# A change to a kernel

A Trainium2 kernel in raw Bass. Each change is traced through the code before it is run; then its result is given, and at the end why.

## The inputs

From the reference program:

~~~python
D_MODEL = 1024
BATCH = 1
SEQ = 512
DEPTH = 2
CHUNK = 64
Q_BLOCK = 128
MIX_WIDTH = D_MODEL
FOX_HEADS = 8
FOX_HEAD_DIM = 64
FOX_WIDTH = FOX_HEADS * FOX_HEAD_DIM
RET_HEADS = 4
RET_HEAD_DIM = 128
RET_WIDTH = RET_HEADS * RET_HEAD_DIM
IN_WIDTH = 3 * FOX_WIDTH + FOX_HEADS + 4 * RET_WIDTH
ROPE_BASE = 10000.0
N_GROUPS = 4
EXPERTS_PER_GROUP = 8
N_EXPERTS = N_GROUPS * EXPERTS_PER_GROUP
TOP_K_INNER = 2
D_EXPERT = D_MODEL // 2
DISPATCH_BLOCK = 128
RMS_EPS = 1e-6
kernel_name = 'hybrid_fox_retnet_hmoe_trunk'
_drawn_inputs = setup_inputs
def setup_inputs(seed: int = 0) -> dict:
    key = jax.random.key(seed)
    ks = jax.random.split(key, 14)
    f32 = jnp.float32
    def nrm(k, shape, scale):
        return jax.random.normal(k, shape, f32) * scale
    return {
        'x': nrm(ks[0], (BATCH, SEQ, D_MODEL), 1.0),
        'norm_mix_w': 1.0 + nrm(ks[1], (DEPTH, D_MODEL), 0.1),
        'w_in': nrm(ks[2], (DEPTH, D_MODEL, IN_WIDTH), D_MODEL ** -0.5),
        'fox_forget_b': jax.random.uniform(ks[3], (DEPTH, FOX_HEADS), f32, 1.0, 3.0),
        'w_out': nrm(ks[4], (DEPTH, MIX_WIDTH, D_MODEL), MIX_WIDTH ** -0.5),
        'norm_ffn_w': 1.0 + nrm(ks[5], (DEPTH, D_MODEL), 0.1),
        'w_router_group': nrm(ks[6], (DEPTH, D_MODEL, N_GROUPS), D_MODEL ** -0.5),
        'b_router_group': nrm(ks[7], (DEPTH, N_GROUPS), 0.01),
        'w_router_expert': nrm(ks[8], (DEPTH, D_MODEL, N_EXPERTS), D_MODEL ** -0.5),
        'b_router_expert': nrm(ks[9], (DEPTH, N_EXPERTS), 0.01),
        'w_expert_gate': nrm(ks[10], (DEPTH, N_EXPERTS, D_MODEL, D_EXPERT), D_MODEL ** -0.5),
        'w_expert_up': nrm(ks[11], (DEPTH, N_EXPERTS, D_MODEL, D_EXPERT), D_MODEL ** -0.5),
        'w_expert_down': nrm(ks[12], (DEPTH, N_EXPERTS, D_EXPERT, D_MODEL), D_EXPERT ** -0.5),
        'norm_final_w': 1.0 + nrm(ks[13], (D_MODEL,), 0.1),
    }
def setup_inputs(seed=0):
    import zlib
    import numpy as np
    out = dict(_drawn_inputs(seed))
    spreads = {}
    factors = {'b_router_group': 3.272}
    for name, (base, spread) in spreads.items():
        noise = np.random.default_rng([zlib.crc32(name.encode()), seed]).standard_normal(out[name].shape)
        drawn = base * np.exp(spread * noise) if base else spread * noise
        out[name] = __import__('jax').numpy.asarray(drawn.astype(out[name].dtype))
    for name, factor in factors.items():
        out[name] = (out[name] * factor).astype(out[name].dtype)
    return out
~~~

## The kernel

This version passes the check below. Parts that the changes do not touch are left out, as marked.

~~~python
import numpy as np
import concourse.bass as bass
from concourse import mybir
from contextlib import ExitStack
F32 = mybir.dt.float32
F32R = mybir.dt.float32r
I16 = mybir.dt.int16
I32 = mybir.dt.int32
ALU = mybir.AluOpType
ACT = mybir.ActivationFunctionType
AX = mybir.AxisListType
P = 128
DEPTH, T, D = 2, 512, 1024
NT = T // P
KC = D // P
# ... lines 16 to 19 left out
NE = NG * EPG
DE = D // 2
# ... lines 22 to 24 left out
SLOTS = 64
# ... lines 26 to 30 left out
NCOL = NE + NMORE
EMPTY = 2 * T
assert T & (T - 1) == 0
EXPERT = 2 * KC * DE + (DE // P) * D
RING = 3
TAIL = NE % RING or RING
SLAB = KC * P
HT0 = 0
# ... lines 39 to 53 left out
PB0 = MX0 + KC * T
# ... lines 55 to 61 left out
YH0 = PB0
XT0 = YH0 + 4 * 512
XG0 = XT0 + 512
OH0 = XG0 + 2 * 512
# ... lines 66 to 88 left out
    at, out = 0, {}
# ... lines 90 to 116 left out
    half = RD // 2
# ... lines 118 to 138 left out
def steps(layer):
# ... lines 140 to 153 left out
    first = 1 + 8 + 3
# ... lines 155 to 171 left out
    last = [("PT", FH - 2), ("PT", FH - 1)]
# ... lines 173 to 195 left out
def banks():
    acc, uses, where = 0, [0] * 8, {}
    for s in STEPS_OF[0] + [("more",)]:
# ... lines 199 to 203 left out
        if kind in ("S", "V", "rv", "xb"):
            if kind == "xb":
                made = {0: [(("xb", 0), 3), (("xb", 1), 6)], 3: [(("xt", 0), 5), (("xt", 1), 7)]}.get(s[1], [])
            elif kind == "S":
                made = [(("S", 2 * s[1] + i, s[2]), 2 + i) for i in range(2)]
            elif kind == "V":
                made = [(("v", "fv", s[1]), 4 + s[1])] if s[2] == 0 else []
            elif s[1] == 0:
                made = [(("v", "rv", t), t) for t in range(NT)]
            else:
                made = []
# ... lines 215 to 251 left out
def trunk_kernel(nc, x, norm_mix_w, w_in, fox_forget_b, w_out, norm_ffn_w, w_router_group, b_router_group,
                 w_router_expert, b_router_expert, w_expert_gate, w_expert_up, w_expert_down, norm_final_w,
                 const, rope, decay, number, out):
    with ExitStack() as ctx:
# ... lines 256 to 259 left out
        rows_dram = nc.dram_tensor("rows", [2 * T, 512], F32, kind="Internal").ap()
        area = sb("area", [P, AREA])
        area_base = nc.sbuf_base - 4 * AREA
        xres = sb("xres", [P, NT, D])
# ... lines 264 to 275 left out
        slot_tok = sb("slot_tok", [P, NCOL])
        slot_w = sb("slot_w", [P, NCOL])
        gcur = sb("gcur", [P, 1], I32)
        tokn = sb("tokn", [P, T], I16)
# ... lines 280 to 283 left out
        def at(start, n, parts=P):
            return area[0:parts, start:start + n]
        def split(name, start, shape):
            return nc.alloc_sbuf_tensor_at(name, [P, *shape], F32R, offset=area_base + 4 * start)
        h_hi = split("h_hi", HT0, [KC, T])
        h_lo = split("h_lo", HT0 + KC * T, [KC, T])
        w_hi = [split(f"w_hi{i}", WS0 + 2 * i * SLAB, [KC, P]) for i in range(CUT)]
        w_lo = [split(f"w_lo{i}", WS0 + (2 * i + 1) * SLAB, [KC, P]) for i in range(CUT)]
        qT = at(QT0, FP * T).rearrange("p (m t) -> p m t", m=FP)
        kT = at(KT0, FP * T).rearrange("p (m t) -> p m t", m=FP)
        forget = split("forget", CA0, [T])
# ... lines 295 to 301 left out
        mix_hi, mix_lo = split("mix_hi", KT0, [KC, T]), split("mix_lo", MX0, [KC, T])
        wo_hi = [split("wo_hi0", HT0, [KC, 512]), split("wo_hi1", QT0, [KC, 512])]
        wo_lo = [split(f"wo_lo{i}", WO0 + i * KC * 512, [KC, 512]) for i in range(2)]
# ... lines 305 to 307 left out
        prob = [at(start, PLEN) for start in (PB0, PB0 + PLEN, PB2, PB3)]
# ... lines 309 to 312 left out
        xn2 = [at(start, D) for start in XN0]
        wexp = [(at(s * EXPERT, 2 * KC * DE).rearrange("p (g c n) -> p g c n", g=2, c=KC),
                 at(s * EXPERT + 2 * KC * DE, (DE // P) * D).rearrange("p (c n) -> p c n", n=D))
                for s in range(RING)]
        xg = [at(start, 512) for start in (XF0, XG0, XG0 + 512)]
        two_rows = [at(XF0 + i * 512, 512) for i in range(2)]
# ... lines 319 to 327 stand in the diff
            n = int(np.prod(shape))
            v = at(free[0], n)
            free[0] += n
# ... lines 331 to 335 left out
        def rt_one_pass(name, *shape):
            start = -(-free[0] // 8) * 8
            free[0] = start + int(np.prod(shape))
            return split(name, start, list(shape))
        chosen = split("chosen", RA0, [NT, NE])
# ... lines 341 to 345 left out
        near, gs = slot_w[:, 0:NE], slot_w[:, NE:NE + NT * NG].rearrange("p (a b) -> p a b", a=NT)
        o1 = slot_tok[:, 0:NE]
# ... lines 348 to 352 left out
        gsum, ed, wden = (rt(NT) for _ in range(3))
# ... lines 354 to 361 left out
        blkno, rmod, colno, morethan = (rt(TOPK * NT) for _ in range(4))
# ... lines 363 to 370 left out
        assert free[0] <= PB0
        bank = [ctx.enter_context(nc.psum_tensor(f"bank{i}", [P, 512], F32)) for i in range(8)]
# ... lines 373 to 393 left out
        s_rstd = sem("rstd_ready")
# ... lines 395 to 410 left out
        s_rows = [sem(f"rows{i}_saved") for i in range(NT)]
# ... lines 412 to 423 left out
        s_w = [[sem(f"slot{s}_{n}_loaded") for n in ("gate", "up", "down")] for s in range(RING)]
# ... lines 425 to 430 left out
        s_yh, s_yl = sem("block_output_hi_ready"), sem("block_output_lo_ready")
        s_oh = sem("slot_one_hot_ready")
        s_sf = [sem(f"spread{i}_done") for i in range(4)]
        s_sa = [sem(f"spread{i}_added") for i in range(4)]
# ... lines 435 to 441 left out
        ov = [{n: sem(f"further{l}_{n}") for n in (
            "idx", "gathered", "weights", "xt_full", "xt", "gate_up", "silu", "hidden", "hx_full", "hx",
            "down", "onehot", "out_hi", "out_lo", "spread", "half_added", "added_half", "added")} for l in range(DEPTH)]
# ... lines 445 to 459 left out
        def gathered(layer, e):
            first = (RING, RING + 1, 2)[e % RING]
            return 16 * (layer * len(range(first, NE, RING)) + (e - first) // RING + 1)
        def block_turned(layer, e):
            return layer * (NE - 2) + e - 1
# ... lines 465 to 471 stand in the diff
            sp.dma_start(kst[:, 0:P], const[:, 0:P]).then_inc(s_x[0], 16)
            def load_x(t):
                sp.dma_start(xres[:, t, :], x[0, t * P:(t + 1) * P, :]).then_inc(s_x[t], 16)
# ... lines 475 to 505 left out
            def down_rows(layer, e):
                return w_expert_down[layer, bass.ds(e, 1), :, :].rearrange("a (b p j) n -> p (a b) (j n)", b=2, p=P)
            def load_rows(layer, e, slot, i):
                weight = (w_expert_gate, w_expert_up)[i]
                sp.dma_start(wexp[slot][0][:, i, :, :].rearrange("p c n -> p (c n)"),
                             weight[layer, e, :, :].rearrange("(p c) n -> p (c n)", p=P)).then_inc(s_w[slot][i], 16)
# ... lines 512 to 517 left out
            for layer in range(DEPTH):
                if layer == 0:
# ... lines 520 to 524 left out
                    sp.dma_start(tokn[:, :], number).then_inc(s_tokn, 16)
                load_slab(layer, RAW)
                if layer > 0:
                    sp.wait_ge(s_yf, layer * NE)
                    sp.dma_start(at(DK0, RH * T), decay).then_inc(s_tables, 16)
                    for i in range(4):
                        sp.wait_ge(s_sf[i], spread_use(layer - 1, NE - 1, NT - 1))
# ... lines 532 to 558 left out
                def refill_gate_up(e):
                    for i, used in enumerate((s_gh, s_gu)):
# ... lines 561 to 572 left out
                for b, landed in enumerate((s_w[(NE - 1) % RING][2], s_last_down)):
# ... lines 574 to 597 left out
            for t in range(NT):
# ... lines 599 to 602 left out
                sp.dma_start(out[0, t * P:(t + 1) * P, :], at(FN0 + t * D, D)).then_inc(s_out, 16)
            sp.wait_ge(s_out, 16 * NT)
        @block.gpsimd
        def _(pool):
            for layer in range(DEPTH):
# ... lines 608 to 655 left out
                with pool.If(n_more > 0):
                    with pool.Fori(0, NOV) as j:
                        with pool.If(n_more > j):
                            nc.gpsimd.tensor_copy(gcur[:, 0:1], gath[:, bass.ds(j + NE, 1)]).then_inc(o["idx"], 1)
# ... lines 660 to 666 left out
            for half in range(2):
                pool.wait_ge(s_sa[half], spread_use(DEPTH - 1, NE - 1, 0))
            pool.wait_ge(s_fw, 16)
            nc.gpsimd.tensor_tensor(at(FN0, D), xres[:, 0, :], at(FW0, D), ALU.mult).then_inc(s_fxw, 1)
            pool.wait_ge(s_fxw, 1)
            pool.wait_ge(s_rstd, DEPTH * NT + 1)
# ... lines 673 to 675 left out
        def _(act):
# ... lines 677 to 681 left out
            def rstd(src, t, junk, sig):
                link(nc.scalar.activation(junk, src, ACT.Square, accum_out=stat[:, t:t + 1]))
                rstd_of_sum(t, sig)
# ... lines 685 to 692 left out
            for t in (1, 3):
                act.dma_start(xres[:, t, :], x[0, t * P:(t + 1) * P, :]).then_inc(s_x[t], 16)
            act.preload_act_table_set("natural_log_exp_and_others")
            for layer in range(DEPTH):
                def split_slab(n, layer=layer):
                    g = layer * NU + n
                    act.wait_ge(s_slab[g % RAW], 16 * (g // RAW + 1))
                    nc.scalar.activation(w_hi[g % CUT][:, :, :], slab[g % RAW], ACT.Copy).then_inc(s_whi, 1)
# ... lines 701 to 706 left out
                for s in STEPS_OF[layer]:
# ... lines 708 to 723 left out
                    elif kind == "rb":
                        b, n = result(s, layer)
                        is_full(act, s, layer)
                        nc.scalar.activation(rows_rstd, bank[b][:, :], ACT.Copy).then_inc(freed[b], 2)
                    elif kind == "ff":
                        if layer == 0:
                            for i, name in enumerate(("lower", "ones")):
                                nc.scalar.activation(sums[:, i, :], k(name), ACT.Copy).then_inc(s_sums, 1)
                            nc.scalar.activation(head[:, :], k("head"), ACT.Copy).then_inc(s_sums, 1)
# ... lines 733 to 740 left out
                    elif s == ("fq", 0):
                        act.wait_ge(s_ffc, layer + 1)
                        act.wait_ge(s_fz0, layer + 1)
                        for i in (0, 64):
                            nc.scalar.activation(forget[i:i + FH, :], negc, ACT.Copy).then_inc(s_fhi, 1)
                    elif kind in ("fv", "rv"):
                        if s[1] == 3:
                            dst = fv if kind == "fv" else rv
                            for t in range(NT):
                                b, n = result(("v", kind, t), layer)
                                is_full(act, ("v", kind, t), layer)
                                act.wait_ge(s_rstd, layer * NT + t + 1)
# ... lines 753 to 786 left out
                    elif kind == "PT":
# ... lines 788 to 790 left out
                        nc.scalar.activation(probT[h % 2][:, tblk(j):tblk(j) + T - P * j], bank[b][:, P * j:T], ACT.Copy
                                             ).then_inc(freed[b], 2)
                    elif kind == "PV" and s[2] == NT - 1:
# ... lines 794 to 796 left out
                        nc.scalar.activation(mixed[:, m, :], bank[b][:, :], ACT.Copy).then_inc(freed[b], 2)
                    elif kind == "ws":
                        half, c = s[1] // 4, 2 * (s[1] % 4)
                        act.wait_ge(s_wo[half], 16 * (layer + 1))
                        nc.scalar.activation(wo_hi[half][:, c:c + 2, :], wo[half][:, c:c + 2, :], ACT.Copy
                                             ).then_inc(s_woh, 1)
                    elif kind == "mh":
# ... lines 804 to 808 left out
                        nc.scalar.activation(mix_hi[:, m, :], mixed[:, m, :], ACT.Copy).then_inc(s_mh, 1)
# ... lines 810 to 825 left out
                    elif kind == "wo" and s[2] == 0:
                        t = s[1]
                        is_taken(act, s, layer)
                        link(nc.scalar.activation(xn2[t][:, 0:512], xres[:, t, 0:512], ACT.Square,
                                                  accum_out=stat[:, 4 + t:5 + t]))
                        nc.scalar.activation(stat[:, 12 + t:13 + t], stat[:, 4 + t:5 + t], ACT.Identity, bias=k("eps"),
                                             scale=1.0 / D)
                    elif kind == "wo":
                        t = s[1]
                        act.wait_ge(s_xmid, layer * NT + t + 1)
                        link(nc.scalar.activation(xn2[t][:, 512:D], xres[:, t, 512:D], ACT.Square,
                                                  accum_out=stat[:, t:t + 1]))
                        link(nc.scalar.activation(stat[:, 8 + t:9 + t], stat[:, t:t + 1], ACT.Ln,
                                                  bias=stat[:, 12 + t:13 + t], scale=1.0 / D))
# ... lines 840 to 842 left out
                        nc.scalar.activation(xn2[t].rearrange("p (h j q) -> p h j q", h=2, j=4),
                                             xres[:, t, :].rearrange("p (q h j) -> p h j q", h=2, j=4), ACT.Copy,
                                             scale=stat[:, 16 + t:17 + t]).then_inc(s_xn2, 1)
                    elif kind == "fT" and s[2] == 0:
                        b, n = result(s, layer)
                        is_full(act, s, layer)
                        nc.scalar.activation(hT2[s[1] % 2], bank[b][:, :].rearrange("p (c t) -> p c t", c=4), ACT.Copy
                                             ).then_inc(freed[b], 2)
                    elif s == ("xb", NT - 1):
                        b, n = result(("xb", 1), layer)
                        is_full(act, ("xb", 1), layer)
                        nc.scalar.activation(two_rows[1], bank[b][:, :], ACT.Copy).then_inc(freed[b], 2)
# ... lines 855 to 868 left out
                def high_part(e, found=3):
                    act.wait_ge(s_yf, layer * NE + e + 1)
                    nc.scalar.activation(y_hi[e % 2][:, :], bank[found][:, :], ACT.Copy, scale=slot_w[:, e:e + 1]
# ... lines 872 to 883 left out
                with act.If(n_more > 0):
                    with act.Fori(0, NOV) as j:
                        with act.If(n_more > j):
# ... lines 887 to 893 stand in the diff
                    for n in range(RAW):
                        split_slab(n, layer + 1)
                high_part(NE - 1)
# ... lines 897 to 903 stand in the diff
            def link(ins):
                chain[0] += 1
                ins.then_inc(s_dve, 1)
                dve.wait_ge(s_dve, chain[0])
            tt, ts, red = nc.vector.tensor_tensor, nc.vector.tensor_scalar, nc.vector.tensor_reduce
# ... lines 909 to 917 left out
            def rows_of(layer, name, c0, c1):
                b, n = result(name, layer)
                is_full(dve, name, layer)
                found = (bank[b] if name == ("table",) else more_bank)[:, 0:c1 - c0]
                ts(gath[:, c0:c1], found, k("off"), None, ALU.add).then_inc(freed[b], 1)
                return ts(slot_tok[:, c0:c1], found, float(EMPTY), None, ALU.add)
# ... lines 924 to 931 left out
            def slot_weights(layer):
                b, n = result(("wtab",), layer)
                is_full(dve, ("wtab",), layer)
                nc.vector.tensor_copy(slot_w[:, 0:NE], bank[b][:, 0:NE]).then_inc(freed[b], 2)
                is_taken(dve, ("wtab",), layer)
                dve.sem_inc(s_wt, 1)
            def choose_first(layer, t):
# ... lines 939 to 942 left out
                link(stt(out=gfi, in0=g_log, scalar=gm, in1=k("g"), op0=ALU.is_equal, op1=ALU.mult))
                link(red(own_group, gfi, AX.X, ALU.min))
                link(ts(pen, k("g"), own_group, NEG, ALU.not_equal, ALU.mult))
                link(tt(near.rearrange("p (g e) -> p g e", g=NG), e_log, each(pen, EPG), ALU.add))
                link(red(top, near, AX.X, ALU.max))
                link(stt(out=other, in0=near, scalar=top, in1=k("x"), op0=ALU.is_equal, op1=ALU.mult))
                link(red(i1, other, AX.X, ALU.min))
                link(ts(o1, k("x"), i1, None, ALU.is_equal))
            def choose_second(layer, t):
# ... lines 952 to 955 left out
                link(stt(out=other, in0=near, scalar=second, in1=k("x"), op0=ALU.is_equal, op1=ALU.mult))
                link(red(i2, other, AX.X, ALU.min))
                stt(out=chosen[:, t, :], in0=k("x"), scalar=i2, in1=o1, op0=ALU.is_equal, op1=ALU.add
                    ).then_inc(s_hot, 1)
                ts(gs[:, t, :], lgt[:, 0:NG], gmax[:, t:t + 1], None, ALU.subtract).then_inc(s_rin, 1)
            def first_rows(layer):
                tt(ed, m2, m1, ALU.subtract).then_inc(s_rin, 1)
                for kth, found in enumerate((in1, in2)):
                    link(tt(a12f[:, kth, :, :], over(k("x"), NT), each(found, NE), ALU.is_equal))
# ... lines 965 to 967 left out
            def route(layer):
                p_rank = picked(0, rank.unsqueeze(1).broadcast_to([P, TOPK, NT, NE]))
                for c in range(TOPK):
                    own = slice(NT * c, NT * (c + 1))
                    tt(hot_slot[:, own, :], over(k("slot"), NT), each(p_rank[:, own], P), ALU.is_equal
# ... lines 973 to 983 left out
            def add_spread(layer, e, t):
                for half in range(2):
                    i = 2 * (t % 2) + half
                    u = spread_use(layer, e, t)
                    if u > 2:
                        dve.wait_ge(s_sa[i], u - 2)
                    dve.wait_ge(s_sf[i], u)
                    xs = xres[:, t, 512 * half:512 * (half + 1)]
                    tt(xs, xs, bank[4 + i][:, :], ALU.add).then_inc(s_sa[i], 1)
            def final_rows(t):
                if t == 1:
                    dve.wait_ge(s_fw, 16)
                dve.wait_ge(s_rstd, DEPTH * NT + t + 1)
                nc.vector.scalar_tensor_tensor(out=at(FN0 + t * D, D), in0=xres[:, t, :], scalar=stat[:, 16 + t:17 + t],
                                               in1=at(FW0, D), op0=ALU.mult, op1=ALU.mult).then_inc(s_fin, 1)
# ... lines 999 to 1022 left out
            for layer in range(DEPTH):
# ... lines 1024 to 1027 left out
                for s in STEPS_OF[layer]:
# ... lines 1029 to 1047 left out
                    elif kind == "ff":
# ... lines 1049 to 1052 left out
                        tt(z, bank[b][0:FH, :], at(PB0 + 3 * T, T, FH), ALU.add).then_inc(freed[b], 1)
# ... lines 1054 to 1057 left out
                        tt(az, z, at(PB0 + 3 * T, T, FH), ALU.max).then_inc(s_fz, 1)
# ... lines 1059 to 1118 left out
                    elif kind == "S":
# ... lines 1120 to 1129 left out
                        for h, row in heads:
# ... lines 1131 to 1136 left out
                            ts(pr, pr, share, None, ALU.mult).then_inc(s_prob, 1)
# ... lines 1138 to 1168 left out
                    elif kind == "wo":
# ... lines 1170 to 1172 left out
                        xs = xres[:, t, 512 * half:512 * (half + 1)]
# ... lines 1174 to 1201 left out
                    elif kind == "rank":
# ... lines 1203 to 1208 left out
                        for e in range(2):
                            ts(hot_two[t][:, SLOTS * e:SLOTS * (e + 1)], k("slot")[:, 0:SLOTS], rank[:, t, e:e + 1],
                               chosen[:, t, e:e + 1].bitcast(F32), ALU.is_equal, ALU.mult).then_inc(s_first_hot, 1)
                first_rows(layer)
                def take_input(e):
                    if e < 2:
                        for h in range(2):
                            b, n = result(("xt", h), layer)
                            is_full(dve, ("xt", h), layer)
                            found = bank[b][:, :].rearrange("p (j s) -> p j s", j=4)[:, :, SLOTS * e:SLOTS * (e + 1)]
                            made = tt(xT[:, :, h, :], found, wbig[:, :, h, :], ALU.mult)
                            if e == 0 or h:
                                made.then_inc(s_xt, 1)
                            else:
                                link(made)
# ... lines 1224 to 1227 left out
                        return
                    dve.wait_ge(s_xtf, block_turned(layer, e))
                    tt(at(XT0, 512), bank[0][:, :], wbig_flat, ALU.mult).then_inc(s_xt, 1)
# ... lines 1231 to 1242 stand in the diff
                    dve.wait_ge(s_gu, g)
                    gated_product().then_inc(s_h, 1)
                    if e == 0:
                        slot_weights(layer)
                    dve.wait_ge(s_hxf, g)
                    nc.vector.tensor_copy(at(HX0, 256), bank[2][:, 0:256]).then_inc(s_hx, 1)
# ... lines 1249 to 1255 stand in the diff
                        for t in range(2):
# ... lines 1257 to 1263 stand in the diff
                    if e:
                        for t in range(2, 4):
                            add_spread(layer, e - 1, t)
# ... lines 1267 to 1270 left out
                for e in range(NE - 2):
                    if e == 3:
                        b, n = result(("more",), layer)
                        rows_of(layer, ("more",), NE, NCOL)
                        link(nc.vector.tensor_copy(slot_w[:, NE:NCOL], more_bank[:, NMORE:2 * NMORE]))
# ... lines 1276 to 1282 left out
                gated_product().then_inc(s_h, 1)
                dve.wait_ge(s_hxf, g)
                nc.vector.tensor_copy(at(HX0, 256), bank[2][:, 0:256]).then_inc(s_hx, 1)
# ... lines 1286 to 1294 stand in the diff
                with dve.If(n_more > 0):
                    with dve.Fori(0, NOV) as j:
                        with dve.If(n_more > j):
                            dve.wait_ge(o["xt_full"], j + 1)
                            tt(at(XT0, 512), bank[0][:, :], wbig_flat, ALU.mult).then_inc(o["xt"], 1)
                            dve.wait_ge(o["silu"], j + 1)
# ... lines 1301 to 1310 stand in the diff
                                    for half in range(2):
                                        xs = xres[:, t, 512 * half:512 * (half + 1)]
                                        last = tt(xs, xs, bank[4 + 2 * (t % 2) + half][:, :], ALU.add)
                                        last.then_inc(o["half_added"], 1)
                                dve.wait_ge(o["half_added"], j * 8 + 4 * (part + 1))
# ... lines 1316 to 1318 left out
                for t in range(NT - 1 if layer + 1 < DEPTH else NT):
                    add_spread(layer, NE - 1, t)
# ... lines 1321 to 1323 left out
        def _(pe):
            mm, tr = nc.tensor.matmul, nc.tensor.transpose
            ident = k("ident")
            def table(o, hot_col, n, ready=None):
                for i in range(TOPK * NT):
                    if ready is not None and i % NT == 0:
                        pe.wait_ge(s_hots, ready + i // NT + 1)
                    last = mm(o[:, 0:n], hot_slot[:, i, :], hot_col[:, i, 0:n], start=(i == 0),
                              stop=(i == TOPK * NT - 1))
                return last
            def weight_table(o, hot_col):
                for i in range(TOPK * NT):
                    last = mm(o, hot_slot[:, i, :].bitcast(F32), hot_col[:, i, :], start=(i == 0),
                              stop=(i == TOPK * NT - 1))
                return last
            def unread(b, *widths):
                for n in widths:
                    mm(bank[b][:, 0:n], ident, kst[:, 0:n], start=True, stop=True)
            def input_turned(layer, t, half):
                if layer == 0:
                    pe.wait_ge(s_x[t], 16 if t else 32)
                else:
                    pe.wait_ge(s_sa[2 * (t % 2) + half], spread_use(layer - 1, NE - 1, t))
                if t >= 2:
                    pe.wait_ge(s_hlo, 4 * turned(layer, t - 2, half))
                for i in range(4):
                    c = 4 * half + i
                    last = tr(bank[2 * (t % 2) + half][:, P * i:P * (i + 1)], xres[:, t, P * c:P * (c + 1)], ident)
                last.then_inc(s_turned, 1)
            def values(layer, kind, part, t):
                name, g = ("v", kind, t), layer * NU + UNITS.index((kind, part))
                b, n = result(name, layer)
                hi, lo = (w[g % CUT][:, :, :].rearrange("p c n -> p (c n)") for w in (w_hi, w_lo))
                for c in range(2):
                    cc, ends = 2 * part + c, slice(512 * c, 512 * (c + 1))
                    x_hi, x_lo = (h[:, cc, P * t:P * (t + 1)] for h in (h_hi, h_lo))
                    mm(bank[b][:, :], x_hi, hi[:, ends], start=(cc == 0), stop=False)
                    mm(bank[b][:, :], x_lo, hi[:, ends], start=False, stop=False)
                    last = mm(bank[b][:, :], x_hi, lo[:, ends], start=False, stop=(cc == KC - 1))
                return last
            for layer in range(DEPTH):
                srow = layer * FH * NT
                for s in STEPS_OF[layer]:
# ... lines 1367 to 1369 left out
                    if kind in ("PV", "lg"):
                        name, first = ("O" if kind == "PV" else kind, s[1]), s[2] == 0
                    elif kind == "xb":
                        name, first = ("xb", 0), s[1] == 0
                    elif kind == "begin":
                        name, first = ("wo", *s[1:]), True
                    elif kind == "wp":
                        name, first = ("wo", *s[1:3]), s[3] == 0
                    else:
                        name, first = s, kind != "wo"
                    if kind not in ("S", "V", "fv", "rv", "T"):
                        b, n = result(name, layer)
                        o = bank[b]
                        if first:
                            may_fill(pe, name, layer)
                    if kind == "T":
                        if layer == 0 or s[1]:
                            input_turned(layer, s[1], s[2])
                        if layer == 0 and s[2] and s[1] in (1, 2):
                            mm(bank[7][:, :], ident, xres[:, 0, 0:512], start=True, stop=True)
                        continue
                    elif kind == "V":
                        t, part = s[1], s[2]
                        if part == 0:
                            may_fill(pe, ("v", "fv", t), layer)
                            if layer:
                                pe.wait_ge(s_sa[t], spread_use(layer - 1, NE - 1, NT - 2 + t // 2))
                        pe.wait_ge(s_wlo, layer * NU + part + 1)
                        if part < 2:
# ... lines 1399 to 1401 left out
                        last = values(layer, "fv", part, t)
# ... lines 1403 to 1416 left out
                    elif kind == "rb":
                        pe.wait_ge(s_rstd, NT * (layer + 1))
# ... lines 1419 to 1434 left out
                    elif kind == "S":
# ... lines 1436 to 1449 left out
                        for h, _, rows in pair:
                            mm(bank[2 + h % 2][:, 0:width], head[rows, h:h + 1].broadcast_to([32 + FH, P]),
                               forget[rows, 0:width], start=False, stop=True).then_inc(full[2 + h % 2], 1)
# ... lines 1453 to 1460 left out
                    elif kind == "PV":
# ... lines 1462 to 1467 left out
                        for i in range(2):
                            h = 2 * m + i
                            last = mm(o[FD * i:FD * (i + 1), P * j:T], fv[:, j, FD * h:FD * (h + 1)],
                                      probT[i][:, tblk(j):tblk(j) + T - P * j], start=(j == 0), stop=(j == NT - 1))
                    elif kind == "RS":
                        r, j = s[1], s[2]
                        pe.wait_ge(s_rot, layer * 2 * RH + RH + r + 1)
                        last = mm(o[:, P * j:T], rk[:, r, P * j:P * (j + 1)], rq[:, r, P * j:T], start=True, stop=True)
                    elif kind == "RV":
# ... lines 1477 to 1480 left out
                        for j in range(NT):
                            last = mm(o[:, P * j:T], rv[:, j, RD * r:RD * (r + 1)],
                                      prob[r % 2][:, tblk(j):tblk(j) + T - P * j], start=(j == 0), stop=(j == NT - 1))
                    elif kind == "RN":
                        pe.wait_ge(s_sq, layer * RH + s[1] + 1)
                        last = mm(o[:, :], k("ones"), tmp[s[1] % 2], start=True, stop=True)
                    elif kind in ("begin", "wp", "wo"):
# ... lines 1488 to 1490 left out
                        for c in chunks[kind] if kind != "wp" else range(2 * s[3], 2 * s[3] + 2):
# ... lines 1492 to 1496 left out
                            mm(o[:, :], m_hi, w_h, start=(c == 0), stop=False)
                            mm(o[:, :], m_hi, w_l, start=False, stop=False)
                            last = mm(o[:, :], m_lo, w_h, start=False, stop=(c == KC - 1))
                    elif kind == "fT":
                        t, half = s[1], s[2]
                        is_taken(pe, ("wo", t, half), layer)
                        for c in range(4):
                            cc = 4 * half + c
                            last = tr(o[:, P * c:P * (c + 1)], xres[:, t, P * cc:P * (cc + 1)], ident)
                    elif kind == "lg":
# ... lines 1507 to 1510 left out
                        for c in range(4):
                            cc = 4 * half + c
                            last = mm(o[:, 0:NG + NE], hT2[t % 2][:, c, :], rtw[:, layer, cc, :],
                                      start=(cc == 0), stop=(cc == KC - 1))
                    elif kind == "rank":
# ... lines 1516 to 1519 left out
                        for u in range(t):
                            mm(o[:, 0:NE], sums[:, 1, :], chosen[:, u, :], start=(u == 0), stop=False)
                        last = mm(o[:, 0:NE], sums[:, 0, :], chosen[:, t, :], start=(t == 0), stop=True)
                    elif kind == "count":
                        for t in range(NT):
                            last = mm(o[:, 0:NE], sums[:, 1, :], chosen[:, t, :], start=(t == 0), stop=(t == NT - 1))
                    elif kind == "xb":
# ... lines 1527 to 1531 left out
                        for half in range(2):
                            to = result(("xb", half), layer)[0]
                            last = mm(bank[to][:, :], hot_two[t], xn2[t][:, 512 * half:512 * (half + 1)],
# ... lines 1535 to 1549 left out
                    if s == ("lg", NT - 1, 1):
                        is_taken(pe, ("wo", NT - 2, 1), layer)
                        unread(0, 512, 512, 512)
# ... lines 1553 to 1569 left out
                        last.then_inc(full[b], 1)
                def input_transpose(e):
                    pe.wait_ge(s_gat[e % 3], gathered(layer, e))
# ... lines 1573 to 1584 stand in the diff
                    pe.wait_ge(s_yl, g)
                    for t in tiles:
                        for half in range(2):
                            u = spread_use(layer, e, t)
# ... lines 1589 to 1594 stand in the diff
                    w = wexp[slot][0]
                    for i in range(2):
                        if before is not None:
                            before(i)
                        for c in range(KC):
                            if parts and i == 0 and c == 4:
                                pe.wait_ge(s_xt, input_part(layer, 0))
                            for half in range(2):
                                last = mm(bank[i][SLOTS * half:SLOTS * (half + 1), 0:256],
# ... lines 1604 to 1612 left out
                def down(slot, into=3, halves=False):
                    w = wexp[slot][1]
                    for c in range(4):
                        if halves and c == 2:
                            pe.wait_ge(s_last_down, 16 * (layer + 1))
                        for half in range(2):
                            last = mm(bank[into][SLOTS * half:SLOTS * (half + 1), :], hx[:, c % 2, c // 2, :],
# ... lines 1620 to 1625 left out
                def expert_gate_up(e):
                    pe.wait_ge(s_xt, input_part(layer, e) - (e == 0))
                    def ahead(part):
                        pe.wait_ge(s_w[e % RING][part], loads(e))
                    gate_up(e % RING, ahead, e == 0).then_inc(s_gu, 1)
                def expert(e):
# ... lines 1632 to 1642 left out
                    if e:
                        spread_block(e - 1, (0, 1))
# ... lines 1645 to 1654 left out
                    if e:
                        spread_block(e - 1, (2, 3))
                def last_expert():
                    hidden_transpose().then_inc(s_hxf, 1)
# ... lines 1659 to 1665 stand in the diff
                        for name in (("count",), ("table",), ("wtab",)):
                            is_taken(pe, name, layer)
                        may_fill(pe, ("more",), layer)
                    expert(e)
                last_expert()
                o = ov[layer]
                pe.wait_ge(s_more, layer + 1)
# ... lines 1673 to 1679 stand in the diff
                            for c in range(4):
                                last = tr(bank[0][:, P * c:P * (c + 1)], xg[0][:, P * c:P * (c + 1)], ident)
                            last.then_inc(o["xt_full"], 1)
# ... lines 1683 to 1687 left out
                            pe.wait_ge(o["hx"], j + 1)
                            down(0, 1).then_inc(o["down"], 1)
                            pe.wait_ge(o["onehot"], j + 1)
# ... lines 1691 to 1711 stand in the diff
    import numpy as _np
    import concourse.bacc as _bacc
    from concourse import mybir as _mybir
# ... lines 1715 to 1717 left out
    for name, a in [(n, _np.ascontiguousarray(inputs[n])) for n in _INS] + list(constants().items()):
        arrays[f"in_{name}_dram"] = a
        args[name] = nc.dram_tensor(f"in_{name}_dram", a.shape, _mybir.dt.from_np(a.dtype), kind="ExternalInput").ap()
    args["out"] = nc.dram_tensor("out_dram", (1, T, D), F32, kind="ExternalOutput").ap()
# ... lines 1722 to 1724 left out
~~~

## The check

Each version is built for the chip and then run in the instruction-level simulator with its race detector on. The run must end, and the outputs must be finite and agree with the reference within bounds. A version can fail by a data race, a semaphore race, a deadlock, NaN or inf, wrong values, a read of memory that it has not written, or a refusal by the build. The simulator fills memory that was never written with NaN and refuses most reads of bytes that still belong to an earlier tile.

## Change 1, to the kernel above

~~~diff
--- before.py
+++ after.py
@@ -319,9 +319,9 @@
         xT = at(XT0, 512).rearrange("p (j h s) -> p j h s", j=4, h=2)
         sg, hh = at(SG0, 256), at(HH0, 256)
         hx = at(HX0, 256).rearrange("p (j h s) -> p j h s", j=2, h=2)
-        y_hi = [split(f"y_hi{i}", YH0 + i * 1024, [512]) for i in range(2)]
-        y_lo = [split(f"y_lo{i}", YH0 + i * 1024 + 512, [512]) for i in range(2)]
-        onehot = [split(f"onehot{i}", OH0 + i * T, [T]) for i in range(2)]
+        y_hi = [split(f"y_hi{i}", start, [512]) for i, start in enumerate((YH0, YH0 + 1024, EXPERT))]
+        y_lo = [split(f"y_lo{i}", start, [512]) for i, start in enumerate((YH0 + 512, YH0 + 1536, EXPERT + 512))]
+        onehot = [split(f"onehot{i}", start, [T]) for i, start in enumerate((OH0, OH0 + T, EXPERT + 1024))]
         negc = at(TA0, T, FH)
         free = [MX0]
         def rt(*shape):
@@ -465,7 +465,7 @@
         def input_part(layer, e):
             return layer * (NE + 1) + e + 2
         def spread_use(layer, e, t):
-            return 2 * (layer * NE + e) + t // 2 + 1
+            return 2 * (layer * (NE - 1) + min(e, NE - 2)) + t // 2 + 1
         block = ctx.enter_context(nc.Block())
         @block.sync
         def _(sp):
@@ -887,7 +887,7 @@
                             act.wait_ge(o["gate_up"], j + 1)
                             nc.scalar.activation(sg, bank[0][:, 0:256], ACT.Silu).then_inc(o["silu"], 1)
                             act.wait_ge(o["down"], j + 1)
-                            nc.scalar.activation(y_hi[0][:, :], bank[1][:, :], ACT.Copy,
+                            nc.scalar.activation(y_hi[2][:, :], bank[1][:, :], ACT.Copy,
                                                  scale=slot_w[:, bass.ds(j + NE, 1)]).then_inc(o["out_hi"], 1)
                 act.preload_act_table_set("natural_log_exp_and_others")
                 if layer + 1 < DEPTH:
@@ -897,7 +897,7 @@
             for t in range(NT):
                 for half in range(2):
                     act.wait_ge(s_sa[2 * (t % 2) + half], spread_use(DEPTH - 1, NE - 1, t))
-                rstd(xres[:, t, :], t, at(PB0, D), s_rstd)
+                rstd(xres[:, t, :], t, at(HT0, D), s_rstd)
         @block.vector
         def _(dve):
             chain = [0]
@@ -1231,12 +1231,12 @@
                 def gated_product():
                     return tt(hh.rearrange("p (j q) -> p j q", j=2), sg.rearrange("p (q j) -> p j q", j=2),
                               bank[1][:, 0:256].rearrange("p (q j) -> p j q", j=2), ALU.mult)
-                def low_part(e, weight, found=3):
-                    return nc.vector.scalar_tensor_tensor(out=y_lo[e % 2][:, :], in0=bank[found][:, :], scalar=weight,
-                                                          in1=y_hi[e % 2][:, :].bitcast(F32), op0=ALU.mult,
+                def low_part(i, weight, found=3):
+                    return nc.vector.scalar_tensor_tensor(out=y_lo[i][:, :], in0=bank[found][:, :], scalar=weight,
+                                                          in1=y_hi[i][:, :].bitcast(F32), op0=ALU.mult,
                                                           op1=ALU.subtract)
-                def slot_one_hot(e, token):
-                    return ts(onehot[e % 2][:, :], tokn[:, :], token, None, ALU.is_equal)
+                def slot_one_hot(i, token):
+                    return ts(onehot[i][:, :], tokn[:, :], token, None, ALU.is_equal)
                 def hidden(e):
                     g = layer * NE + e + 1
                     dve.wait_ge(s_sg, g)
@@ -1249,7 +1249,7 @@
                     take_input(e + 1)
                     if e == 0:
                         is_taken(dve, ("table",), layer)
-                    slot_one_hot(e, slot_tok[:, e:e + 1]).then_inc(s_oh, 1)
+                    slot_one_hot(e % 2, slot_tok[:, e:e + 1]).then_inc(s_oh, 1)
                     if e == 0:
                         further(layer)
                     if e:
@@ -1257,7 +1257,7 @@
                             add_spread(layer, e - 1, t)
                 def result_low(e, found=3):
                     dve.wait_ge(s_yh, layer * NE + e + 1)
-                    low_part(e, slot_w[:, e:e + 1], found).then_inc(s_yl, 1)
+                    low_part(e % 2, slot_w[:, e:e + 1], found).then_inc(s_yl, 1)
                 def expert(e):
                     hidden(e)
                     result_low(e)
@@ -1286,9 +1286,7 @@
                 result_low(NE - 2, 1)
                 for t in range(2, 4):
                     add_spread(layer, NE - 3, t)
-                slot_one_hot(NE - 1, slot_tok[:, NE - 1:NE]).then_inc(s_oh, 1)
-                for t in range(4):
-                    add_spread(layer, NE - 2, t)
+                slot_one_hot((NE - 1) % 2, slot_tok[:, NE - 1:NE]).then_inc(s_oh, 1)
                 o = ov[layer]
                 dve.wait_ge(s_more, layer + 1)
                 n_more = dve.value_load(ovn[0:1, 0:1], min_val=0, max_val=NOV)
@@ -1301,10 +1299,10 @@
                             gated_product().then_inc(o["hidden"], 1)
                             dve.wait_ge(o["hx_full"], j + 1)
                             nc.vector.tensor_copy(at(HX0, 256), bank[2][:, 0:256]).then_inc(o["hx"], 1)
-                            link_one_hot = slot_one_hot(0, slot_tok[:, bass.ds(j + NE, 1)])
+                            link_one_hot = slot_one_hot(2, slot_tok[:, bass.ds(j + NE, 1)])
                             link_one_hot.then_inc(o["onehot"], 1)
                             dve.wait_ge(o["out_hi"], j + 1)
-                            low_part(0, slot_w[:, bass.ds(j + NE, 1)], 1).then_inc(o["out_lo"], 1)
+                            low_part(2, slot_w[:, bass.ds(j + NE, 1)], 1).then_inc(o["out_lo"], 1)
                             for part in range(2):
                                 dve.wait_ge(o["spread"], j * 2 + (part + 1))
                                 for t in range(2 * part, 2 * part + 2):
@@ -1573,12 +1571,12 @@
                     for j in range(4):
                         last = tr(bank[0][:, P * j:P * (j + 1)], xg[e % 3][:, P * j:P * (j + 1)], ident)
                     last.then_inc(s_xtf, 1)
-                def spread(parity, t):
-                    for w_, part in enumerate((y_hi[parity], y_lo[parity])):
+                def spread(i, t, first=True, final=True):
+                    for w_, part in enumerate((y_hi[i], y_lo[i])):
                         for half in range(2):
                             rows = slice(SLOTS * half, SLOTS * (half + 1))
-                            yield mm(bank[4 + 2 * (t % 2) + half][:, :], onehot[parity][rows, P * t:P * (t + 1)],
-                                     part[rows, :], start=(w_ == 0), stop=(w_ == 1))
+                            yield mm(bank[4 + 2 * (t % 2) + half][:, :], onehot[i][rows, P * t:P * (t + 1)],
+                                     part[rows, :], start=(first and w_ == 0), stop=(final and w_ == 1))
                 def spread_block(e, tiles):
                     g = layer * NE + e + 1
                     pe.wait_ge(s_oh, g)
@@ -1589,6 +1587,20 @@
                             if u > 1:
                                 pe.wait_ge(s_sa[2 * (t % 2) + half], u - 1)
                         made = list(spread(e % 2, t))
+                        for half in range(2):
+                            made[2 + half].then_inc(s_sf[2 * (t % 2) + half], 1)
+                def last_spreads(tiles):
+                    g = (layer + 1) * NE
+                    pe.wait_ge(s_oh, g)
+                    pe.wait_ge(s_yl, g - 1)
+                    for t in tiles:
+                        for half in range(2):
+                            pe.wait_ge(s_sa[2 * (t % 2) + half], spread_use(layer, NE - 1, t) - 1)
+                        for _ in spread(NE % 2, t, final=False):
+                            pass
+                    pe.wait_ge(s_yl, g)
+                    for t in tiles:
+                        made = list(spread((NE - 1) % 2, t, first=False))
                         for half in range(2):
                             made[2 + half].then_inc(s_sf[2 * (t % 2) + half], 1)
                 def gate_up(slot, before=None, parts=False):
@@ -1659,7 +1671,6 @@
                     pe.wait_ge(s_hx, (layer + 1) * NE)
                     pe.wait_ge(s_w[(NE - 1) % RING][2], loads(NE - 1))
                     down((NE - 1) % RING, halves=True).then_inc(s_yf, 1)
-                    spread_block(NE - 2, range(NT))
                 first_transpose()
                 for e in range(NE - 1):
                     if e == 1:
@@ -1673,7 +1684,7 @@
                 n_more = pe.value_load(ovn[0:1, 0:1], min_val=0, max_val=NOV)
                 with pe.If(n_more > 0):
                     for i in range(4):
-                        pe.wait_ge(s_sa[i], spread_use(layer, NE - 2, NT - 1))
+                        pe.wait_ge(s_sa[i], spread_use(layer, NE - 3, NT - 1))
                     with pe.Fori(0, NOV) as j:
                         with pe.If(n_more > j):
                             pe.wait_ge(o["gathered"], (j + 1) * 16)
@@ -1691,21 +1702,21 @@
                             pe.wait_ge(o["out_lo"], j + 1)
                             for part in range(2):
                                 for t in range(2 * part, 2 * part + 2):
-                                    for last in spread(0, t):
+                                    for last in spread(2, t):
                                         pass
                                 last.then_inc(o["spread"], 1)
                                 pe.wait_ge(o["added_half"], j * 2 + (part + 1))
                 if layer + 1 < DEPTH:
-                    unread(0, 512, 256)
-                    spread_block(NE - 1, range(2))
+                    last_spreads(range(2))
                     unread(0, 384)
-                    spread_block(NE - 1, (2,))
+                    last_spreads((2,))
                     for half in range(2):
                         input_turned(layer + 1, 0, half)
                     unread(2, 256)
-                    spread_block(NE - 1, (NT - 1,))
+                    last_spreads((NT - 1,))
                 else:
-                    spread_block(NE - 1, range(NT))
+                    for t in range(0, NT, 2):
+                        last_spreads((t, t + 1))
 _INS = ["x", "norm_mix_w", "w_in", "fox_forget_b", "w_out", "norm_ffn_w", "w_router_group", "b_router_group",
         "w_router_expert", "b_router_expert", "w_expert_gate", "w_expert_up", "w_expert_down", "norm_final_w"]
 def kernel(**inputs):
~~~

### Trace

1. Hunks in order.
   - y_hi, y_lo and onehot gain an index 2 at EXPERT, EXPERT+512 and EXPERT+1024.
   - spread_use now counts NE-1 uses pairs per layer, with experts 30 and 31 sharing one.
   - ACT writes `y_hi[2]` in the further blocks.
   - The final `rstd` junk moves from PB0 to HT0.
   - `low_part` and `slot_one_hot` take a buffer index.
   - DVE drops the four `add_spread(layer, NE - 2, t)`.
   - The further blocks on DVE use index 2.
   - `spread` gains first/final, and `last_spreads` is new.
   - PE drops `spread_block(NE - 2, range(NT))`, and the further wait becomes NE-3.
   - The tail of the layer calls `last_spreads`, and `unread(0, 512, 256)` goes.

2. Constants. KC=8, DE=512, D=1024, NE=32 (NG*EPG, the reference's 4 and 8). EXPERT = 2*8*512 + 4*1024 = 12288. RING=3, so expert 29 is in slot 2, expert 30 in slot 0 and expert 31 in slot 1. Index 2 covers words 12288 to 13823. That is the front of slot 1's gate weights, which end at 16384.

3. Is slot 1 still being read when the further blocks write there? Those blocks compute from slot 0 (`down(0, 1)`). ACT writes y_hi[2] after `act.wait_ge(o["down"], j + 1)`. DVE writes onehot[2] after `o["hx_full"]`. Both increments come from PE matmuls issued after gate_up of expert 31. The Trainium skill states that matmuls start and complete in program order, so the gate reads are over. The down weights of expert 31 start at 20480, outside the range.

4. Does a reload of y[2] in the second trip collide? DVE waits `o["spread"]` at j*2+(part+1) before it adds, so spread(2, t) has read everything before DVE's next trip. ACT's next y_hi[2] write needs the next `down`, which is later on PE. Where the next layer's slabs land, and what gates their DMAs, is left out.

5. Counts of s_sf and s_sa, per bank pair. Experts 0 to 29 give 2 each, so 60; the merged pair gives 2, so 62 per layer. spread_use(0, 31, 0) = 2*30+0+1 = 61, and for t=3 it is 62. spread_use(1, 0, 0) = 2*31+1 = 63, so its wait is s_sa>=62, the whole of layer 0. spread_use(1, 31, 3) = 124. The sync wait `spread_use(layer - 1, NE - 1, NT - 1)` asks 62 and is reached.

6. `last_spreads(range(2))`, layer 0: g=32. s_oh>=32 is met by 32 one-hots, and s_yl>=31 by result_low(30). Banks 4 to 7 need s_sa>=60, the second adds of expert 29. `spread(NE % 2, ...)` is index 0, expert 30's parity. start is on w_=0 only, and no stop yet. Then s_yl>=32, and index 1 runs with start=False and the final stop. made[2] and made[3] are the last writes to the two halves, so s_sf becomes 61 on each bank.

7. Could the start of one group clear another? Within a tile, half 0 and half 1 go to different banks; t=0 uses 4 and 5, t=1 uses 6 and 7. The zero region is a bank by quadrants, so open groups do not touch. No other matmul is issued between the two passes. The 64-row tiles of each half keep their own bank, so two row tiles never meet in one bank.

8. Do the waits form a cycle? PE's wait for s_yl=32 needs result_low(31), hence s_yh from high_part(31), hence s_yf=32 from `down`, which PE issued before. DVE no longer waits for expert 30's spreads before this, so its removed adds matter: had they stayed, s_sf 61 would be awaited too early. With them gone DVE reaches result_low(31), whose call is in a left-out line. Then t=0 and 1 are added (s_sa=61), and `last_spreads((2,))` waits 61 on banks 4 and 5. `input_turned(1, 0, half)` waits 61, and `(NT - 1,)` waits 61 on banks 6 and 7. Every step is supplied.

9. In the last layer the calls are (0,1) and (2,3). s_sf and s_sa reach 123 and then 124. ACT's final waits and Pool's wait of 123 match.

10. The xres chain: add_spread(31, 0) has u=61 and waits s_sa>=59, expert 29's add to that tile. Tile 2 waits 60. Both name the previous ordinary writer. Further adds lie between: they wait o["spread"], and the final adds wait on matmuls issued after `added_half`.

11. The removed spread_block carried s_oh, s_yl>=31 and s_sa waits. Which accesses leaned on them? Expert 30's result is in bank 1 (`result_low(NE - 2, 1)`), and further gate_up rewrites bank 1. PE now waits s_sa >= spread_use(layer, NE-3, 3)=60. Those adds for t=2,3 stand after result_low(30) on DVE, whose queue is strict FIFO. result_low itself followed s_yh, so ACT's bank 1 read is over too. With no further block, the next bank 1 write is `input_turned(1, 0, 1)`, after s_yl>=32.

12. Buffers that live longer: y_hi[0], y_lo[0] and onehot[0] of expert 30 must survive until the last spread. The further blocks now use index 2. onehot[1] for expert 31 is written after add_spread(29, 2..3), hence after its PE readers. high_part(31) writes y_hi[1] after s_yf=32, behind spread_block(29) on PE. The sync queue's s_sf>=62 wait covers both parities. DMAs gated only by s_yf were already unordered with expert 30's spreads.

13. Final rstd: at t=0 it runs with s_sa=123 while tiles 2 and 3 may still read y[0]. PB0 to PB0+1023 is y_hi[0] and y_lo[0], so the old junk address would race. HT0 to HT0+1023 is slot 0's gate area, last read by gate_up(30) or by the further blocks, all before s_sa=123. FN0 and FW0 are defined in left-out lines, so no overlap can be established. The junk address of the layer-start rstd is also left out.

14. Operands: the new tensors are SBUF F32R with distinct names from `split`. Writers and readers keep the same types, offsets are multiples of four bytes, and index 2 is fully written by ACT and DVE before PE reads it. Removing unread(0, 512, 256) removes only filler matmuls.

15. Weighing. No printed line gives a fault. The riskiest access is the longer life of y[0] against the final junk write, closed by `at(HT0, D)`. Next is the bank 1 rewrite, closed by the s_sa wait at NE-3. Unseen addresses leave some doubt. The forecast is that the version passes.

Verdict before the run: it passes the check (chance of passing: 77 in 100).

### Result

The version passed the check. It also gave the right result on a Trainium2 chip.

## Why change 1 passed

A near version failed with a data race:

~~~text
RaceCondition: Single-core race (core 0)
READ(y_hi0_64) without proper synchronization with prior op WRITE(area) which is Activation instruction #620, but this READ is only synchronized with Activation instructions through #619.
Prior Instruction I-2679 : ACT Activation wait:S[spread1_added]>=123 out=[dt.float32@area_set+40960:[[46848, 128], [1, 1024]], dt.float32@stat_set:[[32, 128], [1, 1]]] in=[dt.float32@xres_set:[[4096, 128], [1, 1024]], 0, 1, 0] func=ActivationFunctionType.Square  update:S[scalar_chain]++1
[cut]
~~~

From that version to this one:

~~~diff
--- before.py
+++ after.py
@@ -898,5 +898,5 @@
                 for half in range(2):
                     act.wait_ge(s_sa[2 * (t % 2) + half], spread_use(DEPTH - 1, NE - 1, t))
-                rstd(xres[:, t, :], t, at(PB0, D), s_rstd)
+                rstd(xres[:, t, :], t, at(HT0, D), s_rstd)
         @block.vector
         def _(dve):
~~~

The change lets expert 30's block live longer. `spread_block(NE - 2, range(NT))` used to read `y_hi[0]` and `y_lo[0]` for all four tiles before the last expert's spreads. Now each call of `last_spreads` reads them for its own tiles, between the last expert's spreads. In the last layer, `for t in range(0, NT, 2):` issues tiles 0 and 1, then 2 and 3.

ACT's final `rstd` for tile 0 waits only for `spread_use(DEPTH - 1, NE - 1, t)`, which is 123. That count is reached after the first pair, while PE may still need `y_hi[0]` for the second pair. With `at(PB0, D)` the junk output covers YH0 to YH0+1023, because `YH0 = PB0`. That is exactly `y_hi[0]` and `y_lo[0]`.

The near version's message shows this write: an ACT Square of 1024 words under `spread1_added` >= 123, unordered with `READ(y_hi0_64)`. The reader is in the second `last_spreads` call, because PE issues every read of `y_hi[0]` in the first call before the matmuls that bring the count to 123.

`at(HT0, D)` moves the junk to words 0 to 1023, slot 0's gate weights. Their last PE readers, expert 30's `gate_up` or a further block's, are issued before the final spreads. The rule comes from code and message: the wait must cover the last reader of the overwritten bytes. The Trainium skill states that matmuls complete in program order, which orders those gate reads before 123.

The trace in hindsight. The forecast was right. Step 13 decided it: it placed the old junk address on `y_hi[0]` and `y_lo[0]`, found the count of 123 too early for tiles 2 and 3, and named `at(HT0, D)`, as the near version's message bears out. The counts hold on recounting: 60 after expert 29, 61 and 62 for the merged pair, 63 at the next layer's first use, 123 and 124 at the end.

Steps 3, 8, 11 and 13 rest partly on left-out lines: the `hx_full` increment, the call for expert 31, expert 30's high part, and FN0 and FW0. Step 8 also passes over `split_slab(n, layer + 1)`, which ACT runs before `high_part(NE - 1)`. The passing run settles these doubts for the simulator only as far as the lines in question were executed.

To carry over. When a change postpones the last read of a buffer, list every later write to those bytes, scratch outputs through another name included, and check that each write's wait counts the new last reader.
